# A change to a kernel

A Trainium2 kernel in raw Bass. Each change is traced through the code before it is run; then its result is given, and at the end why.

## The inputs

From the reference program:

~~~python
D_MODEL = 1024
BATCH = 1
SEQ = 256
DEPTH = 2
DEC_BATCH = 8
DEC_SEQ = 1
PAST_LEN = 2048
PAGE_SIZE = 128
N_AB = (DEPTH + 1) // 2
N_C = DEPTH // 2
MIX_WIDTH = D_MODEL
RWKV_WIDTH = MIX_WIDTH // 2
RWKV_HEAD_DIM = 64
RWKV_HEADS = RWKV_WIDTH // RWKV_HEAD_DIM
DECAY_LORA = 64
AAA_LORA = 64
GATE_LORA = 128
RWKV_SPLITS = (RWKV_WIDTH, 2 * RWKV_WIDTH, 3 * RWKV_WIDTH, 3 * RWKV_WIDTH + DECAY_LORA, 3 * RWKV_WIDTH + DECAY_LORA + AAA_LORA)
RWKV_PROJ = 3 * RWKV_WIDTH + DECAY_LORA + AAA_LORA + GATE_LORA
HGRN_WIDTH = MIX_WIDTH - RWKV_WIDTH
HGRN_EXPAND = 128
HGRN_HEADS = HGRN_WIDTH // HGRN_EXPAND
HGRN_PROJ = 4 * HGRN_WIDTH
AB_PROJ = RWKV_PROJ + HGRN_PROJ
SSM_INNER = 2 * D_MODEL
SSM_HEAD_DIM = 64
SSM_HEADS = SSM_INNER // SSM_HEAD_DIM
SSM_STATE = 128
SSM_GROUPS = 4
SSM_HPG = SSM_HEADS // SSM_GROUPS
CONV_WIDTH = 4
CONV_DIM = SSM_INNER + 2 * SSM_GROUPS * SSM_STATE
SSM_PROJ = SSM_INNER + CONV_DIM + SSM_HEADS
CHUNK = 64
PEER_HEADS = 8
PEER_TOPK = 16
~~~

The reference program's inputs, by name, type and shape:

~~~text
x_prompt: float32 [1, 256, 1024]
x_sample: float32 [8, 1, 1024]
state_rwkv_shift: float32 [1, 8, 1792]
state_rwkv: float32 [1, 8, 8, 64, 64]
state_hgrn: float32 [1, 8, 4, 128, 128]
state_ssm: float32 [1, 8, 32, 64, 128]
state_conv: float32 [1, 8, 3, 3072]
norm_mix: float32 [2, 1024]
norm_ffn: float32 [2, 1024]
norm_final: float32 [1024]
ab_w_in: float32 [1, 1024, 3840]
ab_w_out: float32 [1, 1024, 1024]
rwkv_mu: float32 [1, 1792]
rwkv_w0: float32 [1, 512]
rwkv_w_up: float32 [1, 64, 512]
rwkv_a0: float32 [1, 512]
rwkv_a_up: float32 [1, 64, 512]
rwkv_g_up: float32 [1, 128, 512]
rwkv_k_k: float32 [1, 512]
rwkv_k_a: float32 [1, 512]
rwkv_r_k: float32 [1, 8, 64]
rwkv_gn_w: float32 [1, 512]
rwkv_gn_b: float32 [1, 512]
hgrn_lower_bounds: float32 [1, 512]
hgrn_norm_w: float32 [1, 128]
ssm_w_in: float32 [1, 1024, 5152]
ssm_conv_w: float32 [1, 4, 3072]
ssm_conv_b: float32 [1, 3072]
ssm_dt_bias: float32 [1, 32]
ssm_a_log: float32 [1, 32]
ssm_d: float32 [1, 32]
ssm_norm_w: float32 [1, 2048]
ssm_w_out: float32 [1, 2048, 1024]
peer_w_q: float32 [2, 1024, 2048]
peer_sub_keys: float32 [2, 2, 8, 128, 128]
peer_u: float32 [2, 16384, 1024]
peer_v: float32 [2, 16384, 1024]
~~~

## The kernel

This version passes the check below. Parts that the changes do not touch are left out, as marked.

~~~python
from contextlib import ExitStack
import concourse.bass as bass
from concourse import mybir
F32 = mybir.dt.float32
F32R = mybir.dt.float32r
BF16 = mybir.dt.bfloat16
U32 = mybir.dt.uint32
ACT = mybir.ActivationFunctionType
ALU = mybir.AluOpType
AX_X = mybir.AxisListType.X
P = 128
D_MODEL = 1024
# ... lines 13 to 20 left out
        self.sem = nc.alloc_semaphore(name)
        self.at = 0
    def inc(self, ins, by=1):
        ins.then_inc(self.sem, by)
        self.at += by
        return self.at
# ... lines 27 to 64 left out
    def sb(self, ctx, name, shape, dt=F32):
        self.names += 1
        return ctx.enter_context(self.nc.sbuf_tensor(f"{name}_{self.names}", shape, dt))[:]
# ... lines 68 to 84 left out
    core.ident = core.sb(ctx, "ident", [P, P])
    core.ones = core.sb(ctx, "ones", [P, P])
    core.index_row = core.sb(ctx, "index_row", [P, P])
    core.index2 = core.sb(ctx, "index2", [P, P, 2], BF16)
    core.ident_bf = core.sb(ctx, "ident_bf", [P, P], BF16)
    core.sample_token = core.sb(ctx, "sample_token", [SAMPLE_ROWS, DEC], BF16)
    core.sample_head = core.sb(ctx, "sample_head", [SAMPLE_ROWS, PEER_HEADS], BF16)
# ... lines 92 to 109 left out
def rms_norm(core, x, weight, out, hi=None, lo=None, room=None):
# ... lines 111 to 116 left out
        half = KC // 2
# ... lines 118 to 173 left out
class Ring:
# ... lines 175 to 178 left out
        self.room, self.halves = core.shared(ctx, "weights_halves", [P, 2, RING, D_MODEL], F32R)
# ... lines 180 to 193 left out
    def make_hi(self, act, end):
        for n in range(self.next_hi, min(end, len(self.sources))):
# ... lines 196 to 199 left out
            act.copy(self.halves[:, 0, slot, :], self.raw[:, slot, :]).then_inc(self.hi_made, 1)
            self.next_hi = n + 1
    def make_lo(self, pool, end):
        for n in range(self.next_lo, min(end, len(self.sources))):
            slot = n % RING
            pool.wait_ge(self.hi_made, n + 1)
            pool.tensor_tensor(self.halves[:, 1, slot, :], self.raw[:, slot, :],
                               self.halves[:, 0, slot, :].bitcast(F32), ALU.subtract).then_inc(self.lo_made, 1)
# ... lines 208 to 214 left out
        last = len(rhs) - 1
        for half, side in ((0, 0), (0, 1), (1, 0)):
# ... lines 217 to 225 left out
def project(core, first, n, rhs_hi, rhs_lo, dst, parts=1, residual=False, beside=None, ahead=True):
# ... lines 227 to 276 left out
SETS = 2 * PEER_HEADS
# ... lines 278 to 328 left out
        last = dve.max(top[:, 0:8], values)
# ... lines 330 to 333 left out
        last = dve.match_replace(values, top[:, 0:8], values, LOWEST)
    link(last)
    for values, top, index in rows:
        last = dve.max(top[:, 8:16], values)
    link(last)
    for values, top, index in rows:
        last = dve.max_index(index[:, 8:16], top[:, 8:16], values)
# ... lines 341 to 365 left out
    for half in range(2):
        link(dve.tensor_tensor(c.hit, c.rank_f[:, half].unsqueeze(3).broadcast_to(shape), steps, ALU.is_equal))
        link(dve.tensor_tensor(c.hit, c.ids[:, :, half, :].unsqueeze(2).broadcast_to(shape), c.hit, ALU.mult))
        with core.nc.allow_low_precision(reason="one integer below 128 and zeros"):
# ... lines 370 to 379 left out
def peer(core, x, norm_w, sub_keys, first):
# ... lines 381 to 384 left out
    with ExitStack() as ctx:
# ... lines 386 to 397 left out
        rms_norm(core, x, norm_w, room.take([P, KC, T]), h_hi, h_lo, room=room)
# ... lines 399 to 427 left out
        with nc.Block() as block:
# ... lines 429 to 438 left out
            def _(pe):
# ... lines 440 to 464 left out
                for j in range(KEYS):
                    bank = (SETS + j) % RING
# ... lines 467 to 524 left out
            def _(act):
# ... lines 526 to 549 left out
                for j in range(KEYS):
                    bank = projected[(SETS + j) % RING]
# ... lines 552 to 663 left out
HALVES = SEQ // P
CHUNK = 64
CHUNKS = SEQ // CHUNK
RWKV_TILES = 4
# ... lines 668 to 706 left out
def sum_features(core, weights, src, banks, n, start=0, width=T):
# ... lines 708 to 712 left out
def head_norm(core, ones, o, scale, eps, finish, centre=False):
# ... lines 714 to 754 left out
AB_ORDER = [12, 13, 4, 5, 6, 7, 0, 1, 2, 3] + list(range(8, 12)) + list(range(14, AB_TILES))
LORA_BANKS = 5
def ab_project(core, d, first, par, mask, lora, gup, shift, p, last_rows, h_hi, h_lo, w, temp):
# ... lines 758 to 760 left out
    hidden, work, rate, key_scale, diff = (temp[name] for name in ("hidden", "work", "rate", "key_scale", "diff"))
    decay, grow, before, logs = (temp["logs4"][:, n] for n in range(4))
# ... lines 763 to 767 left out
    with ExitStack() as ctx:
# ... lines 769 to 773 left out
        inc = lambda name, ins: counts[name].inc(ins)
        sem = lambda name: counts[name].sem
        lora_bank = lambda n: lora_banks[n % LORA_BANKS][:, 0:T]
        with nc.Block() as block:
# ... lines 778 to 791 left out
            def _(pe):
                def small(n, weights, rhs):
# ... lines 794 to 873 left out
            def _(dve):
                link = Link(dve, core.dve_done)
                def mix(at):
                    u, bank = AB_ORDER[at], banks[at % RING]
# ... lines 878 to 926 left out
def rwkv_prompt(core, mask, w, out, state_out, aside):
# ... lines 928 to 930 left out
    with ExitStack() as ctx:
# ... lines 932 to 1057 left out
        with ExitStack() as ps:
            four = core.ring.scratch()[:, 0:4 * 512].rearrange("p (n f) -> p n f", n=4)
            state, grown = (four[:, n].rearrange("p (a j) -> p a j", a=RWKV_TILES) for n in (0, 1))
# ... lines 1061 to 1070 left out
            with nc.Block() as block:
                @block.tensor
                def _(pe):
                    for c in range(CHUNKS):
# ... lines 1075 to 1078 left out
                        for tile in range(RWKV_TILES):
                            pe.matmul(b_rhs[at, tile * P:(tile + 1) * P], ar[:, tile, half, 0, at], state[:, tile, :],
                                      start=True, stop=False, skip_group_check=True)
                            for hp in range(2):
                                cols = slice(tile * P + 64 * hp, tile * P + 64 * hp + 64)
                                last = pe.matmul(b_rhs[at, cols], quad[:, combo_of[hp, tile, half], 2, at],
                                                 toks[:, v_tok, half, cols], start=False, stop=hp == 1,
                                                 skip_group_check=True)
# ... lines 1087 to 1139 left out
def rwkv_sample(core, mask, w, out, state_in, state_out):
    nc = core.nc
    wide = [P, RWKV_TILES, DEC, 64]
    with ExitStack() as ctx:
        state = core.sb(ctx, "state", wide)
        new = core.sb(ctx, "new", wide)
        work = core.sb(ctx, "work", wide)
        values = core.sb(ctx, "values", wide)
        decay = core.sb(ctx, "decay", [P, RWKV_TILES, DEC])
# ... lines 1149 to 1177 left out
        with nc.Block() as block:
            @block.vector
            def _(dve):
                link = Link(dve, core.dve_done)
                for tile in range(RWKV_TILES):
                    dve.tensor_tensor(work[:, tile], got(reads[tile]), sample("b")[:, tile], ALU.mult)
                    last = dve.tensor_tensor(values[:, tile], got(spread[tile]), sample("key")[:, tile], ALU.mult)
                link(last)
                link(dve.tensor_tensor(new, new, work, ALU.subtract))
                link(dve.tensor_tensor(new, new, values, ALU.add))
                dve.tensor_tensor(work, new, mixed(0), ALU.mult)
        with nc.Block() as block:
            @block.tensor
            def _(pe):
                for tile in range(RWKV_TILES):
                    pe.matmul(reads[tile][:, :], core.block_ones, flat(work, tile), start=True, stop=True)
# ... lines 1194 to 1217 left out
HGRN_TILES = 4
LEVELS = 7
SMALLEST_LOG = 1.0842021724855044e-19
def hgrn_prompt(core, mask, values, q, key, logs, out, state_out, sample_reads):
    nc = core.nc
    flat = lambda a: a.rearrange("p t n -> p (t n)")
    with ExitStack() as ctx:
        att = core.sb(ctx, "att", [P, HALVES, HGRN_TILES, P])
        with ExitStack() as local:
# ... lines 1227 to 1229 left out
            masked = core.sb(local, "masked", [P, 2, HALVES, HGRN_TILES, P])
# ... lines 1231 to 1239 left out
            with nc.Block() as block:
                @block.vector
                def _(dve):
                    def gaps(level):
                        w = 1 << level
                        if level >= 2:
                            dve.wait_ge(core.tile_evicted.sem, scaled0 + level - 1)
                        g = flat(logs).rearrange("p (n j) -> p n j", j=2 * w)
                        to = gap[:, level % 2, :].rearrange("p (n j) -> p n j", j=2 * w)
                        middle = g[:, :, w - 1:w].broadcast_to((P, HGRN_TILES * SEQ // (2 * w), w))
                        dve.tensor_tensor(to[:, :, 0:w], middle, g[:, :, 0:w], ALU.subtract)
                        core.dve_done.inc(dve.tensor_tensor(to[:, :, w:2 * w], g[:, :, w:2 * w], middle, ALU.subtract))
# ... lines 1252 to 1263 left out
                    def cover(level, to, which):
# ... lines 1265 to 1268 left out
                        for half in range(HALVES):
                            last = dve.tensor_tensor(to[:, half], banks[2 * slot + half][:, :].rearrange(
                                "p (a j) -> p a j", a=4), which.broadcast_to((P, 4, P)), ALU.mult)
                        core.part_multiplied.inc(last)
                    gaps(0)
                    cover(-1, att, core.ident.unsqueeze(1))
                    gaps(1)
                    for level in range(LEVELS):
                        scale(level)
                        if level + 2 < LEVELS:
                            gaps(level + 2)
# ... lines 1280 to 1284 left out
                def _(act):
                    for level in range(LEVELS):
                        act.wait_ge(core.dve_done.sem, gap0 + level + 1)
                        core.act_done.inc(act.activation(gap[:, level % 2, :], gap[:, level % 2, :], ACT.Exp))
                @block.tensor
                def _(pe):
                    for n in range(LEVELS + 1):
# ... lines 1292 to 1295 left out
                        for half in range(HALVES):
# ... lines 1297 to 1315 left out
        decay = core.sb(ctx, "decay", [P, HGRN_TILES, SEQ])
        late = core.sb(ctx, "late", [P, HGRN_TILES, SEQ])
        toks = core.sb(ctx, "toks", [P, 2, HALVES, 512])
        state = core.sb(ctx, "state", [P, HGRN_TILES, P])
        halves = lambda a: a.rearrange("p t (h j) -> p (t h) j", h=HALVES)
        with nc.Block() as block:
            @block.vector
            def _(dve):
                g = halves(logs)
                dve.tensor_tensor(halves(late), g[:, :, P - 1:P].broadcast_to((P, 8, P)), g, ALU.subtract)
        with nc.Block() as block:
            @block.scalar
            def _(act):
                act.activation(decay, logs, ACT.Exp)
                act.activation(late, late, ACT.Exp)
        with nc.Block() as block:
            @block.vector
            def _(dve):
                dve.tensor_tensor(late, late, key, ALU.mult)
                dve.tensor_tensor(q, q, decay, ALU.mult)
        turned = core.banks(ctx, "turned", 4)
        done0 = core.pe_done.at
        with nc.Block() as block:
            @block.tensor
            def _(pe):
                for kind, src in enumerate((values, late)):
                    for half in range(HALVES):
# ... lines 1343 to 1354 left out
        with nc.Block() as block:
            @block.tensor
            def _(pe):
                for half in range(HALVES):
# ... lines 1359 to 1363 left out
                for half in range(HALVES):
                    if half:
                        pe.wait_ge(core.dve_done.sem, first_state + 1)
                    for tile in range(HGRN_TILES):
# ... lines 1368 to 1370 left out
                        if half:
                            last = pe.matmul(b_out[half][:, cols], state[:, tile, :], q[:, tile, half * P:(half + 1) * P],
# ... lines 1373 to 1375 left out
            def _(dve):
                dve.wait_ge(core.pe_done.sem, done0 + 1)
                core.dve_done.inc(dve.tensor_copy(state, b_state[0][:, :].rearrange("p (a j) -> p a j", a=4)))
                dve.wait_ge(core.pe_done.sem, done0 + 4)
                for tile in range(HGRN_TILES):
                    dve.scalar_tensor_tensor(state[:, tile, :], state[:, tile, :], decay[:, tile, SEQ - 1:SEQ],
                                             b_state[1][:, tile * P:(tile + 1) * P], ALU.mult, ALU.add)
            @block.scalar
            def _(act):
                for half in range(HALVES):
# ... lines 1386 to 1388 left out
        with nc.Block() as block:
            @block.sync
            def _(sp):
                core.stored.inc(sp.dma_start(state_out, state), 16)
                sp.wait_ge(core.stored.sem, core.stored.at)
def hgrn_sample(core, values, q, key, forget, state, state_out):
    nc = core.nc
    wide = [P, HGRN_TILES, DEC, P]
    with ExitStack() as ctx:
        work = core.sb(ctx, "work", wide)
        each = lambda a: a.unsqueeze(3).broadcast_to(tuple(wide))
        with ExitStack() as ps:
            banks = core.banks(ps, "spread", 8)
            done0 = core.pe_done.at
            with nc.Block() as block:
                @block.tensor
                def _(pe):
                    for n in range(8):
                        for s in range(4 * n, 4 * n + 4):
                            last = pe.matmul(banks[n][:, (s % 4) * P:(s % 4 + 1) * P],
                                             values[:, s // DEC, s % DEC:s % DEC + 1].broadcast_to((P, P)),
# ... lines 1410 to 1412 left out
                def _(dve):
                    core.wait_loads(dve)
                    link = Link(dve, core.dve_done)
                    link(dve.tensor_tensor(state, state, each(forget), ALU.mult))
                    for n in range(8):
                        dve.wait_ge(core.pe_done.sem, done0 + n + 1)
                        tile, b = n // 2, 4 * (n % 2)
                        last = dve.tensor_tensor(work[:, tile, b:b + 4, :], banks[n][:, :].rearrange(
                            "p (b v) -> p b v", b=4), each(key)[:, tile, b:b + 4, :], ALU.mult)
                    link(last)
                    dve.tensor_tensor(state, state, work, ALU.add)
    with nc.Block() as block:
        @block.sync
        def _(sp):
            core.stored.inc(sp.dma_start(state_out, state), 16)
    def reads(pe, bank, n):
        for s in range(4 * n, 4 * n + 4):
            pe.matmul(bank[:, s:s + 1], state[:, s // DEC, s % DEC, :], q[:, s // DEC, s % DEC:s % DEC + 1],
# ... lines 1431 to 1436 left out
def hgrn(core, par, mask, p, out, state_in, prompt_state, sample_state):
# ... lines 1438 to 1440 left out
    with ExitStack() as ctx:
# ... lines 1442 to 1445 left out
        small = core.sb(ctx, "small", [P, 3, HGRN_TILES, DEC])
        sample_states = core.sb(ctx, "sample_states", [P, HGRN_TILES, DEC, P])
        with ExitStack() as local:
            logf = core.sb(local, "logf", prompt)
            bound = core.sb(local, "bound", [P, 4, HGRN_TILES])
            with nc.Block() as block:
# ... lines 1452 to 1455 left out
                def _(act):
                    act.copy(q, p[:, 14:18, 0:SEQ])
                    act.copy(small[:, 0], p[:, 14:18, SEQ:T])
                @block.vector
                def _(dve):
                    dve.tensor_tensor(bound[:, 0], par("bound"), par("bound"), ALU.subtract)
            with nc.Block() as block:
                @block.scalar
                def _(act):
                    act.activation(bound[:, 1], bound[:, 0], ACT.Exp)
            with nc.Block() as block:
                @block.vector
                def _(dve):
# ... lines 1469 to 1471 left out
                    link(dve.tensor_tensor(bound[:, 2], bound[:, 0], bound[:, 0], ALU.subtract))
# ... lines 1473 to 1478 left out
                    dve.tensor_scalar(small[:, 1], forget[:, :, SEQ:T], -1.0, 1.0, ALU.mult, ALU.add)
                    dve.tensor_copy(small[:, 2], forget[:, :, SEQ:T])
# ... lines 1481 to 1491 left out
        reads = hgrn_sample(core, p[:, 22:26, SEQ:T], small[:, 0], small[:, 1], small[:, 2], sample_states, sample_state)
# ... lines 1493 to 1501 left out
def mixer_ab(core, x, d, norm, first):
    nc = core.nc
    with ExitStack() as ctx:
# ... lines 1505 to 1514 left out
        core.block_ones = mask[:, MASK_BLOCKS, :]
        with ExitStack() as local:
            w = {name: core.sb(local, name, [P, RWKV_TILES, T]) for name in ("logw", "gate", "kk", "b", "bonus")}
            w["ar"] = core.sb(local, "ar", [P, RWKV_TILES, HALVES, 2, P])
# ... lines 1519 to 1521 left out
            with ExitStack() as inner:
# ... lines 1523 to 1525 left out
                for name in ("work", "rate", "key_scale"):
# ... lines 1527 to 1549 left out
HEADS = 32
# ... lines 1551 to 1565 left out
ROWS = 3 * HEADS
CONV_BANKS = 5
STACK = 2 * HEADS + DEC
def mixer_ssm(core, x, d, norm, first):
    nc = core.nc
    with ExitStack() as ctx:
        causal = core.sb(ctx, "causal", [P, 1, P])
# ... lines 1573 to 1578 left out
        with ExitStack() as local:
            c = core.sb(local, "c", [P, CONV_TILES, T])
            s = {"log_sum": core.sb(local, "log_sum", [ROWS, SEQ]),
                 "log_parts": core.sb(local, "log_parts", [ROWS, SEQ], BF16),
                 "pick": core.sb(local, "pick", [ROWS, HEADS]),
                 "pick_bf": core.sb(local, "pick_bf", [ROWS, HEADS], BF16),
                 "expand": core.sb(local, "expand", [ROWS, INNER], BF16),
                 "end_diagonal": core.sb(local, "end_diagonal", [HEADS, HALVES, HEADS]),
                 "a_all": core.sb(local, "a_all", [P, DEC, HEADS])}
# ... lines 1588 to 1590 left out
            with ExitStack() as inner:
# ... lines 1592 to 1597 left out
                with nc.Block() as block:
                    @block.sync
                    def _(sp):
                        for at in range(0, ROWS, HEADS):
                            core.load(sp, w_dt[:, :, at:at + HEADS], d["ssm_w_dt"])
                            core.load(sp, heads[at:at + HEADS, 0:2], d["ssm_heads"])
                        core.load(sp, rows, d["conv_in"])
                        core.load(sp, params, d["ssm_params"])
                        core.load(sp, causal, d["masks"][:, MASK_CAUSAL:MASK_CAUSAL + 1, :])
# ... lines 1607 to 1614 left out
            ssm_scan(core, d, causal, par, c, xdt, s, states, z, y, c_mask)
# ... lines 1616 to 1620 left out
def ssm_project(core, d, first, par, h, h_hi, h_lo, scan, z, c, rows, next_rows, tails, w_dt, heads, s, xdt, states,
# ... lines 1622 to 1625 left out
    log_sum, log_parts, end_diagonal = s["log_sum"], s["log_parts"], s["end_diagonal"]
    with ExitStack() as ctx:
# ... lines 1628 to 1633 left out
        a_diagonal = core.sb(ctx, "a_diagonal", [HEADS, DEC, HEADS])
        banks = core.banks(ctx, "projected", 8)
        small, spread = banks[CONV_BANKS], banks[CONV_BANKS + 1:8]
# ... lines 1637 to 1640 left out
        inc = lambda name, ins: counts[name].inc(ins)
        sem = lambda name: counts[name].sem
        with nc.Block() as block:
# ... lines 1644 to 1653 left out
            def _(pool):
                pool.wait_ge(core.loaded.sem, loads0)
                for j in range(TAPS - 1):
                    w = par("conv_w")[:, j * CONV_TILES:(j + 1) * CONV_TILES].unsqueeze(2)
                    last = pool.tensor_tensor(term[:, j], rows[:, :, j, :], w.broadcast_to((P, CONV_TILES, DEC)), ALU.mult)
# ... lines 1659 to 1661 left out
                inc("term_made", pool.tensor_tensor(
                    term[:, 0], term[:, 0], par("conv_b").unsqueeze(2).broadcast_to((P, CONV_TILES, DEC)), ALU.add))
# ... lines 1664 to 1667 left out
            def _(pe):
                pe.wait_ge(core.loaded.sem, loads0)
                for m in range(SSM_TILES):
# ... lines 1671 to 1679 left out
                    if m == 0:
                        for k in range(KC):
                            last = pe.matmul(small[0:ROWS, 0:T], w_dt[:, k, :], h[:, k, :], start=k == 0, stop=k == KC - 1)
                        inc("dt_summed", last)
                    if m == 25:
                        pe.wait_ge(sem("a_placed"), 1)
                        inc("a_spread", pe.matmul(small[:, 0:DEC * HEADS], core.ones[0:HEADS, :],
# ... lines 1687 to 1696 left out
            def _(act):
# ... lines 1698 to 1701 left out
                act.activation(heads[:, 2:3], heads[:, 1:2], ACT.Exp)
                ring.make_hi(act, first + RING)
                for m in range(SSM_TILES):
                    ring.make_hi(act, min(first + m + RING, end))
                    if m == 2:
                        act.wait_ge(sem("size_made"), 1)
                        inc("size_exp", act.activation(rest[:, 0:SEQ], rest[:, 0:SEQ], ACT.Exp, scale=-1.0))
                        inc("size_exp", act.activation(a, a, ACT.Exp, scale=-1.0))
                    if m == 16:
                        act.wait_ge(sem("log_made"), 1)
                        inc("a_made", act.activation(a, log_a[:, SEQ:T], ACT.Exp))
                    if m == 27:
                        act.wait_ge(sem("a_spread"), 1)
                        inc("a_ready", act.copy(s["a_all"], small[:, 0:DEC * HEADS].rearrange("p (b h) -> p b h", b=DEC)))
# ... lines 1716 to 1718 left out
                    bank = banks[m % CONV_BANKS]
                    if m < CONV_TILES:
                        act.activation(c[:, m, 0:SEQ], bank[:, 0:SEQ], ACT.Identity, bias=par("conv_b", m),
                                       scale=par("conv_w", (TAPS - 1) * CONV_TILES + m))
                        act.copy(tails[:, m, :], bank[:, SEQ - TAPS + 1:SEQ])
                        inc("evicted", act.copy(next_rows[:, m, TAPS - 2, :], bank[:, SEQ:T]))
                    else:
                        inc("evicted", act.activation(z[:, m - CONV_TILES, :], bank[:, 0:T], ACT.Silu))
            @block.vector
            def _(dve):
# ... lines 1729 to 1746 left out
                dve.tensor_copy(s["expand"].rearrange("p (h v) -> p h v", h=HEADS),
                                s["pick_bf"].unsqueeze(2).broadcast_to((ROWS, HEADS, 64)))
                dve.wait_ge(core.loaded.sem, loads0)
                dve.wait_ge(sem("dt_summed"), 1)
                link(dve.tensor_scalar(log_a, small[0:ROWS, 0:T], heads[:, 0:1], None, ALU.add))
# ... lines 1752 to 1784 left out
                for n, (parts, whole, left) in enumerate(((log_parts, log_sum, rest[:, 0:SEQ]), (dt_parts, dt, rest))):
                    mid, low = slice(HEADS, 2 * HEADS), slice(2 * HEADS, ROWS)
                    link(dve.tensor_copy(parts, whole))
                    link(dve.tensor_tensor(left, whole, parts, ALU.subtract))
# ... lines 1789 to 1791 left out
                    link(dve.tensor_tensor(left[low], left[low], parts[low], ALU.subtract))
                    link(dve.tensor_copy(parts[low], left[low]))
                    conv(14 + 2 * n)
                for half in range(HALVES):
                    at = half * P + P - 1
                    last = dve.tensor_scalar(end_diagonal[:, half, :], core.ident[0:HEADS, 0:HEADS],
                                             log_sum[0:HEADS, at:at + 1], None, ALU.mult)
# ... lines 1799 to 1802 left out
                inc("a_placed", dve.tensor_tensor(
                    a_diagonal, a[0:HEADS].unsqueeze(2).broadcast_to((HEADS, DEC, HEADS)),
                    core.ident[0:HEADS, 0:HEADS].unsqueeze(1).broadcast_to((HEADS, DEC, HEADS)), ALU.mult))
# ... lines 1806 to 1816 left out
def ssm_scan(core, d, causal, par, c, xdt, s, states, z, y, c_mask):
    nc, ring = core.nc, core.ring
    log_sum, log_parts, expand, end_diagonal, a_all = (
        s[name] for name in ("log_sum", "log_parts", "expand", "end_diagonal", "a_all"))
    pick, pick_bf = s["pick"], s["pick_bf"]
    squares = xdt
    room = Room(ring.scratch())
    x_late = room.take([P, HALVES, INNER])
    b_tok = room.take([P, HALVES, 512])
    inside = room.take([P, HALVES, GROUPS, P])
    halves = [slice(0, P), slice(P, 2 * P)]
    with ExitStack() as own:
        x_tok = core.sb(own, "x_tok", [P, HALVES, INNER])
        x_stack = core.sb(own, "x_stack", [STACK, INNER], F32R)
# ... lines 1831 to 1841 stand in the diff
        columns_hi = stack_room.bitcast(F32R)
        banks = core.banks(own, "scan", 8)
        outer, row_banks, y_bank, wide, reading = banks[0:2], banks[2:4], banks[4], banks[5], banks[6]
# ... lines 1845 to 1851 stand in the diff
        inc = lambda name, ins: counts[name].inc(ins)
        sem = lambda name: counts[name].sem
        stored0 = core.stored.at
        loaded0 = [k.at - 16 for k in core.state_loaded]
        jobs = [(x_tok, half, q, xdt, 4 * q) for half in range(HALVES) for q in range(4)]
        jobs += [(b_tok, half, 0, c, 16) for half in range(HALVES)]
        job_bank = lambda n: (y_bank, wide, reading)[n % 3]
        with nc.Block() as block:
            @block.sync
            def _(sp):
                for b in range(DEC):
                    sp.wait_ge(sem("updated"), GROUPS * (b + 1))
                    core.state_stored[b % SSM_SLOTS].inc(
                        sp.dma_start(d["ssm_sample"][:, b, :], states[:, b % SSM_SLOTS, :]), 16)
                    if b >= 1 and b - 1 + SSM_SLOTS < DEC:
                        n = b - 1 + SSM_SLOTS
                        sp.wait_ge(core.state_stored[n % SSM_SLOTS].sem, 16 * (n // SSM_SLOTS))
                        sp.wait_ge(sem("token_out"), n - SSM_SLOTS + 1)
# ... lines 1870 to 1872 left out
                core.stored.inc(sp.dma_start(d["ssm_prompt"], state), 16)
            @block.tensor
            def _(pe):
                for half in range(HALVES):
                    pe.transpose(small[:, half * HEADS:(half + 1) * HEADS], log_sum[0:HEADS, halves[half]],
                                 core.ident[0:HEADS, 0:HEADS])
                inc("ends_spread", pe.matmul(small[:, 64:64 + HALVES * HEADS], core.ones[0:HEADS, :],
                                             end_diagonal.rearrange("p a h -> p (a h)"), start=True, stop=True))
                for n, (dst, half, q, src, at) in enumerate(jobs):
                    if n >= 3:
                        pe.wait_ge(sem("late_made"), n - 2)
                    for i in range(4):
                        last = pe.transpose(job_bank(n)[:, i * P:(i + 1) * P], src[:, at + i, halves[half]], core.ident)
                    inc("tok_turned", last)
                    if n == 3:
                        for half in range(HALVES):
                            for g in range(GROUPS):
                                last = pe.matmul(row_banks[half][:, g * P:(g + 1) * P], c[:, 16 + g, halves[half]],
                                                 c[:, 20 + g, halves[half]], start=True, stop=True)
                        inc("cb_made", last)
                pe.wait_ge(sem("upper_made"), 2)
                pe.wait_ge(sem("stack_made"), 1)
# ... lines 1895 to 1901 left out
                def spread(b, g):
                    n = GROUPS * b + g
                    if n >= 2:
                        pe.wait_ge(sem("updated"), n - 1)
                    if g == 0:
                        pe.wait_ge(sem("b_masked"), b + 1)
                    inc("outer_made", pe.matmul(outer[g % 2][:, :], b_masked[:, b % 2, g * P:(g + 1) * P],
                                                x_stack[:, g * 512:(g + 1) * 512], start=True, stop=True))
                def outputs(b, g):
                    pe.wait_ge(sem("updated"), GROUPS * b + g + 1)
                    last = pe.matmul(reading[0:GROUPS * DEC, :], c_mask[:, g, b, :],
                                     states[:, b % SSM_SLOTS, g * 512:(g + 1) * 512],
                                     start=b == 0 and g == 0, stop=b == DEC - 1 and g == GROUPS - 1,
                                     skip_group_check=True)
                    if g == GROUPS - 1:
                        inc("token_out", last)
# ... lines 1918 to 1930 stand in the diff
                        pe.wait_ge(sem("carry_used"), g + 1)
                    elif g:
                        pe.wait_ge(sem("state_ended"), g)
                    else:
                        pe.wait_ge(sem("tok_copied"), len(jobs))
                        pe.wait_ge(sem("late_made"), 8)
                    inc("state_added", pe.matmul(wide[:, :], b_tok[:, half, g * P:(g + 1) * P],
                                                 x_late[:, half, g * 512:(g + 1) * 512], start=True, stop=True))
                def grow(g):
# ... lines 1940 to 1943 left out
                    for i in range(4):
                        at = (4 * g + i) * P
                        last = pe.matmul(small[:, i * P:(i + 1) * P], expand[:, at:at + P], log_parts[:, halves[1]],
                                         start=True, stop=True)
                    inc("grow_made", last)
                def outcome(n):
                    half, g = work[n]
# ... lines 1951 to 1955 left out
                    for h in range(8):
                        last = pe.matmul(y_bank[64 * (h % 2):64 * (h % 2) + 64, (h // 2) * P:(h // 2 + 1) * P],
                                         x_tok[:, half, (8 * g + h) * 64:(8 * g + h + 1) * 64], decay[:, n % 2, h, :],
                                         start=True, stop=True)
                    inc("y_made", last)
                def carry(g):
                    pe.wait_ge(sem("state_begun"), g + 1)
                    for tile in range(4 * g, 4 * g + 4):
                        last = pe.matmul(wide[:, (tile % 4) * P:(tile % 4 + 1) * P], state[:, tile * P:(tile + 1) * P],
                                         c[:, 20 + g, halves[1]], start=True, stop=True)
# ... lines 1966 to 1969 left out
                for n, (half, g) in enumerate(work):
                    if n + 1 < len(work):
# ... lines 1972 to 1984 left out
                pe.wait_ge(sem("read_copied"), 1)
                pe.wait_ge(sem("grow_exp"), GROUPS)
                for i in range(4):
                    last = pe.transpose(small[:, 32 * i:32 * i + 32], read_rows[:, i * P:(i + 1) * P],
                                        core.ident[0:GROUPS * DEC, 0:GROUPS * DEC])
                inc("read_turned", last)
            @block.scalar
            def _(act):
                def mask_token(b):
                    if b >= 2:
                        act.wait_ge(sem("outer_made"), GROUPS * (b - 1))
                    inc("b_masked", act.activation(b_masked[:, b % 2, :], b_stack, ACT.Copy, scale=pick[0:STACK, b:b + 1]))
                def square(g):
                    at = slice(4 * g, 4 * g + 4)
                    act.wait_ge(sem("gated"), g + 1)
                    inc("squared", act.activation(squares[:, at, 0:SEQ], y[:, at, 0:SEQ], ACT.Square))
                act.wait_ge(core.stored.sem, stored0)
                act.wait_ge(sem("late_ready"), 1)
                inc("late_exp", act.activation(late, late, ACT.Exp))
                inc("late_exp", act.activation(last_end, last_end, ACT.Exp))
                act.wait_ge(sem("stack_cleared"), 1)
                act.copy(columns_hi[:, 0:16, 0:DEC], xdt[:, :, SEQ:T])
                inc("upper_made", act.copy(columns_hi[:, 16:20, 0:DEC], c[:, 16:20, SEQ:T]))
                act.copy(columns_hi[:, 16:20, HEADS:HEADS + DEC], c[:, 16:20, SEQ:T])
                inc("upper_made", act.copy(columns_hi[:, 0:16, 2 * HEADS:STACK], xdt[:, :, SEQ:T]))
                for n, (dst, half, q, src, at) in enumerate(jobs):
                    act.wait_ge(sem("tok_turned"), n + 1)
                    inc("tok_copied", act.copy(dst[:, half, q * 512:(q + 1) * 512], job_bank(n)[:, :]))
                for q in range(5):
                    act.wait_ge(sem("row_turned"), q + 1)
                    to = x_stack[:, q * 512:(q + 1) * 512] if q < 4 else b_stack
                    inc("row_copied", act.copy(to, outer[q % 2][0:STACK, :]))
                act.wait_ge(sem("row_copied"), 5)
                mask_token(0)
                mask_token(1)
# ... lines 2020 to 2027 stand in the diff
                            act.wait_ge(sem("y_copied"), 2 * g - 2)
                        inc("grow_exp", act.activation(grown[:, g % 2, :], small[:, :], ACT.Exp))
                        if g:
                            square(g - 1)
                act.wait_ge(sem("token_out"), DEC)
                inc("read_copied", act.copy(read_rows, reading[0:GROUPS * DEC, :]))
                square(GROUPS - 1)
                act.wait_ge(sem("gated"), GROUPS + 1)
                inc("squared", act.activation(squares[:, :, SEQ:T], y[:, :, SEQ:T], ACT.Square))
            @block.gpsimd
            def _(pool):
                def add_up(g):
                    at = 4 * g
                    pool.wait_ge(sem("squared"), g + 1)
                    inc("paired", pool.tensor_tensor(squares[:, at:at + 2, 0:SEQ], squares[:, at:at + 2, 0:SEQ],
                                                     squares[:, at + 2:at + 4, 0:SEQ], ALU.add))
                    pool.wait_ge(sem("paired"), g + 1)
                    inc("summed", pool.tensor_tensor(squares[:, at, 0:SEQ], squares[:, at, 0:SEQ],
                                                     squares[:, at + 1, 0:SEQ], ALU.add))
                pool.wait_ge(core.stored.sem, stored0)
                for n, (half, g) in enumerate(work):
                    b, slot = n, n % SSM_SLOTS
                    pool.wait_ge(core.state_loaded[slot].sem, loaded0[slot] + 16 * (b // SSM_SLOTS + 1))
                    s = states[:, slot, :].rearrange("p (h v) -> p h v", h=HEADS)
                    inc("decayed", pool.tensor_tensor(
                        s, s, a_all[:, b, :].unsqueeze(2).broadcast_to((P, HEADS, 64)), ALU.mult))
                    pool.wait_ge(sem("gaps_exp"), n + 1)
                    inc("weighted", pool.tensor_tensor(decay[:, n % 2], decay[:, n % 2],
                                                       inside[:, half, g:g + 1, :].broadcast_to((P, 8, P)), ALU.mult))
                    if half == 0 and g:
                        add_up(g - 1)
                add_up(GROUPS - 1)
                pool.wait_ge(sem("squared"), GROUPS + 1)
                groups = squares[:, :, SEQ:T].rearrange("p (g i) b -> p g i b", g=GROUPS)
                inc("paired", pool.tensor_tensor(groups[:, :, 0:2], groups[:, :, 0:2], groups[:, :, 2:4], ALU.add))
                pool.wait_ge(sem("paired"), GROUPS + 1)
                inc("summed", pool.tensor_tensor(groups[:, :, 0], groups[:, :, 0], groups[:, :, 1], ALU.add))
            @block.vector
# ... lines 2066 to 2081 stand in the diff
                        dve.wait_ge(sem("outer_made"), GROUPS * b + g + 1)
                        s = states[:, b % SSM_SLOTS, g * 512:(g + 1) * 512]
                        inc("updated", dve.tensor_tensor(s, outer[g % 2][:, :], s, ALU.add))
                def begin_state(g):
                    dve.wait_ge(sem("state_added"), 2 * g + 1)
                    inc("state_begun", dve.tensor_copy(state[:, g * 512:(g + 1) * 512], wide[:, :]))
                def scale_state(g):
                    heads = state[:, g * 512:(g + 1) * 512].rearrange("p (h v) -> p h v", h=8)
                    inc("end_scaled", dve.tensor_tensor(
                        heads, heads, last_end[:, 8 * g:8 * g + 8].unsqueeze(2).broadcast_to((P, 8, 64)), ALU.mult))
                def end_state(g):
                    s = state[:, g * 512:(g + 1) * 512]
# ... lines 2094 to 2096 left out
                def gate(g):
# ... lines 2098 to 2103 left out
                    inc("gated", dve.tensor_tensor(y[:, at, 0:SEQ], y[:, at, 0:SEQ], z[:, at, 0:SEQ], ALU.mult))
                def finish(n):
                    half, g = work[n]
                    to = y[:, 4 * g:4 * g + 4, halves[half]]
# ... lines 2108 to 2110 left out
                        dve.wait_ge(sem("grow_exp"), g + 1)
                        inc("carry_used", dve.tensor_tensor(carried, wide[:, :], carried, ALU.mult))
                        dve.wait_ge(sem("carry_used"), g + 1)
                    dve.wait_ge(sem("y_made"), n + 1)
                    if half:
                        inc("y_copied", dve.tensor_tensor(to, four(y_bank[:, :]), four(carried), ALU.add))
                    else:
                        inc("y_copied", dve.tensor_copy(to, four(y_bank[:, :])))
# ... lines 2119 to 2127 stand in the diff
                                  ALU.subtract)
                inc("stack_made", dve.tensor_tensor(columns_hi[:, 16:20, 2 * HEADS:STACK], c[:, 16:20, SEQ:T],
                                                    stack_room[:, 16:20, 0:DEC], ALU.subtract))
                dve.wait_ge(sem("late_exp"), 2)
                for n in range(8):
                    half, q = jobs[n][1:3]
                    dve.wait_ge(sem("tok_copied"), n + 1)
                    inc("late_made", dve.tensor_tensor(
                        x_late[:, half, q * 512:(q + 1) * 512].rearrange("p (h v) -> p h v", h=8),
                        job_bank(n)[:, :].rearrange("p (h v) -> p h v", h=8),
                        late[:, half, 8 * q:8 * q + 8].unsqueeze(2).broadcast_to((P, 8, 64)), ALU.mult))
                dve.wait_ge(sem("cb_made"), 1)
                for half in range(HALVES):
                    last = dve.tensor_tensor(inside[:, half], four(row_banks[half][:, :]),
# ... lines 2142 to 2154 stand in the diff
                        update(n + 1)
                    finish(n)
                    if half:
                        scale_state(g)
                        if g < GROUPS - 1:
                            gate(g)
                end_state(GROUPS - 1)
                gate(GROUPS - 1)
                y_sample, z_sample, skipped = y[:, :, SEQ:T], z[:, :, SEQ:T], xdt[:, :, SEQ:T]
                link(dve.tensor_tensor(skipped, c[:, 0:INNER_TILES, SEQ:T],
                                       par("skip").unsqueeze(2).broadcast_to((P, INNER_TILES, DEC)), ALU.mult))
                dve.wait_ge(sem("read_turned"), 1)
                for i in range(4):
                    last = dve.tensor_tensor(y[:, i:INNER_TILES:4, SEQ:T],
                                             small[:, 32 * i:32 * i + 32].rearrange("p (g b) -> p g b", b=DEC),
                                             xdt[:, i:INNER_TILES:4, SEQ:T], ALU.add)
                link(last)
                inc("gated", dve.tensor_tensor(y_sample, y_sample, z_sample, ALU.mult))
def ssm_out(core, par, squares, y, hi, lo, root, x, first):
# ... lines 2174 to 2176 left out
    with ExitStack() as ctx:
# ... lines 2178 to 2183 left out
        inc = lambda name, ins: counts[name].inc(ins)
        sem = lambda name: counts[name].sem
        stored0 = core.stored.at
        with nc.Block() as block:
# ... lines 2188 to 2213 left out
            def _(pool):
                def make_lo(g):
                    pool.wait_ge(sem("hi_made"), g + 1)
                    inc("lo_made", pool.tensor_tensor(lo[:, tiles(g), :], y[:, tiles(g), :],
                                                      hi[:, tiles(g), :].bitcast(F32), ALU.subtract))
# ... lines 2219 to 2319 left out
def ssm_back(r):
# ... lines 2321 to 2324 left out
    ssm = np.transpose(np.reshape(r["ssm_prompt"], (P, HEADS, 64)), (1, 2, 0))[None, None]
    s_ssm = np.transpose(np.reshape(r["ssm_sample"], (P, DEC, HEADS, 64)), (1, 2, 3, 0))[None]
# ... lines 2327 to 2329 left out
        core = Core(nc, ctx)
# ... lines 2331 to 2344 left out
        core.ring = Ring(core, ctx, sources)
# ... lines 2346 to 2382 left out
~~~

## The check

Each version is built for the chip and then run in the instruction-level simulator with its race detector on. The run must end, and the outputs must be finite and agree with the reference within bounds. A version can fail by a data race, a semaphore race, a deadlock, NaN or inf, wrong values, a read of memory that it has not written, or a refusal by the build. The simulator fills memory that was never written with NaN and refuses most reads of bytes that still belong to an earlier tile.

## Change 1, to the kernel above

~~~diff
--- before.py
+++ after.py
@@ -1831,11 +1831,13 @@
         b_stack = core.sb(own, "b_stack", [STACK, 512])
         b_masked = core.sb(own, "b_masked", [STACK, 2, 512], F32R)
         sum_tok = core.sb(own, "sum_tok", [P, HALVES, HEADS])
-        late = core.sb(own, "late", [P, HALVES, HEADS])
+        less_sum = core.sb(own, "less_sum", [P, HALVES, HEADS])
         last_end = core.sb(own, "last_end", [P, HEADS])
         grown = core.sb(own, "grown", [P, 2, 512])
         decay = core.sb(own, "decay", [P, 2, 8, P])
+        never = sum_tok.rearrange("p a h -> p (a h)").bitcast(BF16)
         state = core.sb(own, "state", [P, INNER])
+        late = state[:, 0:HALVES * HEADS].rearrange("p (a h) -> p a h", a=HALVES)
         read_rows = b_stack[0:GROUPS * DEC, :]
         columns = Room(decay.rearrange("p a h t -> p (a h t)"))
         stack_room = columns.take([P, INNER_TILES + GROUPS, STACK])
@@ -1845,7 +1847,7 @@
         small = banks[7]
         work = [(half, g) for g in range(GROUPS) for half in range(HALVES)]
         names = ("ends_spread", "cb_made", "row_turned", "row_copied", "b_masked", "tok_turned", "tok_copied", "late_ready", "late_exp",
-                 "late_made", "inside_made", "stack_cleared", "upper_made", "stack_made", "read_copied", "read_turned", "gated", "squared", "paired", "summed", "outer_made", "updated", "decayed", "token_out", "rows_made", "gaps_made",
+                 "late_made", "inside_made", "stack_cleared", "upper_made", "stack_made", "read_copied", "read_turned", "gated", "squared", "paired", "summed", "outer_made", "updated", "decayed", "token_out", "rows_made",
                  "gaps_exp", "weighted", "y_made", "y_copied", "state_added", "state_begun", "grow_made", "grow_exp",
                  "carry_made", "carry_used", "end_scaled", "state_ended")
         counts = {name: Count(nc, name) for name in names}
@@ -1918,13 +1920,16 @@
                 def log_rows(n):
                     half, g = work[n]
                     if n:
-                        pe.wait_ge(sem("gaps_made"), n)
+                        pe.wait_ge(sem("gaps_exp"), n)
                     else:
                         pe.wait_ge(sem("inside_made"), 1)
                     for h in range(8):
                         last = pe.matmul(row_banks[h // 4][:, (h % 4) * P:(h % 4 + 1) * P],
                                          pick_bf[:, 8 * g + h:8 * g + h + 1].broadcast_to((ROWS, P)),
-                                         log_parts[:, halves[half]], start=True, stop=True)
+                                         log_parts[:, halves[half]], start=True, stop=False, skip_group_check=True)
+                    for bank in row_banks:
+                        last = pe.matmul(bank[:, :], core.ident_bf, never.unsqueeze(1).broadcast_to((P, 4, P)), start=False,
+                                         stop=True, skip_group_check=True)
                     inc("rows_made", last)
                 def add(half, g):
                     if half:
@@ -2020,8 +2025,13 @@
                 for n, (half, g) in enumerate(work):
                     if 2 <= n + 1 < DEC:
                         mask_token(n + 1)
-                    act.wait_ge(sem("gaps_made"), n + 1)
-                    inc("gaps_exp", act.activation(decay[:, n % 2], decay[:, n % 2], ACT.Exp))
+                    act.wait_ge(sem("rows_made"), n + 1)
+                    if n >= 2:
+                        act.wait_ge(sem("y_made"), n - 1)
+                    for h in range(8):
+                        last = act.activation(decay[:, n % 2, h, :], row_banks[h // 4][:, (h % 4) * P:(h % 4 + 1) * P],
+                                              ACT.Exp, bias=less_sum[:, half, 8 * g + h:8 * g + h + 1])
+                    inc("gaps_exp", last)
                     if half == 0:
                         act.wait_ge(sem("grow_made"), g + 1)
                         if g >= 2:
@@ -2066,16 +2076,6 @@
             def _(dve):
                 link = Link(dve, core.dve_done)
                 four = lambda t: t.rearrange("p (a j) -> p a j", a=4)
-                def gaps(n):
-                    half, g = work[n]
-                    dve.wait_ge(sem("rows_made"), n + 1)
-                    if n >= 2:
-                        dve.wait_ge(sem("y_made"), n - 1)
-                    for h in range(8):
-                        last = dve.tensor_scalar(decay[:, n % 2, h, :],
-                                                 row_banks[h // 4][:, (h % 4) * P:(h % 4 + 1) * P],
-                                                 sum_tok[:, half, 8 * g + h:8 * g + h + 1], 0.0, ALU.subtract, ALU.min)
-                    inc("gaps_made", last)
                 def update(b):
                     dve.wait_ge(sem("decayed"), b + 1)
                     for g in range(GROUPS):
@@ -2119,9 +2119,11 @@
                 dve.wait_ge(core.stored.sem, stored0)
                 inc("stack_cleared", dve.memset(stack_room, 0.0))
                 dve.wait_ge(sem("ends_spread"), 1)
-                link(dve.tensor_copy(sum_tok, small[:, 0:64].rearrange("p (a h) -> p a h", a=HALVES)))
+                link(dve.tensor_scalar(less_sum, small[:, 0:64].rearrange("p (a h) -> p a h", a=HALVES), -1.0, None,
+                                       ALU.mult))
                 ends = small[:, 64:128].rearrange("p (a h) -> p a h", a=HALVES)
-                dve.tensor_tensor(late, ends, sum_tok, ALU.subtract)
+                dve.tensor_tensor(late, ends, less_sum, ALU.add)
+                dve.tensor_scalar(never, causal[:, 0, :], -1.0, 1e30, ALU.add, ALU.mult)
                 inc("late_ready", dve.tensor_copy(last_end, ends[:, 1]))
                 dve.wait_ge(sem("upper_made"), 1)
                 dve.tensor_tensor(columns_hi[:, 0:16, HEADS:HEADS + DEC], xdt[:, :, SEQ:T], stack_room[:, 0:16, 0:DEC],
@@ -2142,13 +2144,10 @@
                                              causal.broadcast_to((P, GROUPS, P)), ALU.mult)
                 inc("inside_made", last)
                 dve.wait_ge(sem("row_turned"), 5)
-                gaps(0)
                 update(0)
                 for n, (half, g) in enumerate(work):
                     if half == 0 and g:
                         end_state(g - 1)
-                    if n + 1 < len(work):
-                        gaps(n + 1)
                     if half == 0:
                         begin_state(g)
                     if n + 1 < DEC:
~~~

### Trace

1. The hunks in order.
 - Hunk 1: `late` becomes a view of `state[:, 0:64]`; `less_sum` [P,2,32] is new; `never` is a bf16 view of `sum_tok` (64 fp32 words, so 128 bf16).
 - Hunk 2: the count `gaps_made` goes.
 - Hunk 3: `log_rows` waits on `gaps_exp`; its eight matmuls become `stop=False`, and one extra 512-column matmul per row bank adds `never`.
 - Hunk 4: ACT reads `row_banks` directly, with bias `less_sum`, into `decay`.
 - Hunk 5: DVE `gaps` goes.
 - Hunk 6: `less_sum`, `late` and `never` are written on DVE.
 - Hunk 7: the `gaps` calls go.

2. `late` over `state`: does a state write meet a late read? DVE writes `late`, ACT exponentiates it after `late_ready`, and DVE reads it in the eight `late_made` operations after `late_exp` 2. The first printed write to the state is `begin_state(0)` on columns 0:512, after `state_added` 1. The PE issues that matmul only after `pe.wait_ge(sem("late_made"), 8)`. All eight reads are finished, so the alias closes.

3. `less_sum` and signs. `less_sum` = -1 times the turned sums. `link(...)` comes before `dve.tensor_tensor(late, ends, less_sum, ALU.add)`, giving ends minus sum as before. ACT reads `less_sum` as a [P,1] fp32 bias much later, after its `late_ready` wait. This closes.

4. `never`: (causal-1)*1e30 is 0 where causal is 1 and -1e30 where it is 0. This is finite in bf16. `sum_tok` has no other printed reader. The PE reads `never` after `inside_made`, which is a later DVE instruction in the FIFO, with waits such as `late_exp` and `late_made` between. `ident_bf` is [P,P] bf16, and the moving operand [P,4,P] has 512 columns, one bank. The identity product is never[s,t] in each of four blocks, the same orientation as `inside` times causal. Operands are legal.

5. Semaphores. Every printed `gaps_made` wait and increment is removed. For n=0 the PE waits `inside_made`. For n=1 it waits `gaps_exp` 1, so ACT has read both banks. For n=7 it waits 7. ACT iteration 0 waits `rows_made` 1; iteration 2 waits `y_made` 1, meaning outcome 0 has read decay slot 0; iteration 7 waits `y_made` 6, meaning outcome 5 has read slot 1. The first decay write also overlays `stack_room`; ACT has passed `row_turned` 5, so the column reads are over. The reuse closes.

6. Does the new PE-to-ACT loop lock? ACT iteration n needs `rows_made` n+1, and `log_rows(n)` needs `gaps_exp` n. These descend. The `mask_token` and `grow_made` waits depend on the PE loop body, whose order is partly left out. No cycle shows in the printed lines.

7. The written bits in `row_banks[0]`. Trip h=0 writes columns 0:128 with `start=True`; h=1 writes 128:256 with `start=True`; h=2 writes 256:384; h=3 writes 384:512. Is each start confined to its own columns? The Trainium skill's PSUM page says that a first-flag matmul clears the written bits of the whole 2 KiB bank in the quadrants it writes, leaving the data. All 128 partitions are written, so all four quadrants are cleared each time.
 After h=0 the bits of 0:128 are set. The start of h=1 clears them and sets 128:256. The start of h=2 clears those, and h=3 leaves only 384:512 set. Bank 1 does the same for h=4..7.

8. The added matmul is `start=False` over all 512 columns. Columns 384:512 have their bits set, so the mask is added properly. Columns 0:384 have clear bits, and a matmul without the flag overwrites there. The log rows of heads 0, 1, 2 and 4, 5, 6 of each group are replaced by 0 or -1e30. `skip_group_check=True` does not change the hardware bits. Before the change this pattern was harmless, because nothing accumulated after the starts. The printed `b_rhs` code in `rwkv_prompt` differs: each tile's accumulations follow its own start before the next start.

9. What ACT then computes. For h=0, n=0: decay[s,t] = exp(0 - sum[s]) where s<=t, instead of exp(sum[t]-sum[s]). The mask still gives exp(-1e30-sum), which is 0. The factor exp(sum[t]), which held the exponent at or below about 0, is gone. The sums are logs of decay: `late` = exp(ends-sum) and `grown` = exp(`log_parts`) treat them as negative and restarted per half of 128 tokens. So -sum[s] is positive and grows with s, for six of every eight heads. The old clamp `ALU.min` with 0.0 is gone too.

10. Finite or not? fp32 exp overflows near 88.7. Over 128 tokens this takes an average decay step of about 0.7 in any one of 24 affected heads in either half. The step is a softplus-like dt times an exponentiated per-head rate (`heads[:, 2:3]`). The parameter values are not printed, so overflow is not proved. A step of 0.7 is what a zero dt argument with a rate of 1 gives, and larger rates exceed it. Some heads passing the limit is likely. The infinity would then enter `weighted` through `inside`, and `y_made`, where inf against zero products also gives NaN.

11. Remaining places. `rows_made` is incremented by the last mask matmul, on bank 1; MATMULs complete in program order, so bank 0 is done as well. ACT reads in PSUM are legal. Space grows by 256 bytes for `less_sum` and loses 256 for `late`, so it stands.

12. Weighing. The bank-wide clear in step 7 is met on every schedule and spoils three quarters of the decay blocks. Races and deadlock find no printed support. The result is wrong in any case; the unbounded positive exponent makes an infinity the likelier first report, with finite wrong values as the alternative if all decay sums stay small. The forecast is a failure with NaN or inf.

Verdict before the run: it produces NaN or inf (chance of passing: 17 in 100).

### Result

The version produced NaN or inf.

~~~text
NonfiniteError: dt.float32@scan_139_2_set+128:[[512, 128], [1, 128]]_acted has 990 nonfinite elements, 6.04248046875%
~~~

## Trying a fix

Step 7 found it, and steps 9 and 10 the overflow. `scan_139_2` is `row_banks[0]` and `+128` is h=1, a wiped head. Of 16384 elements, 990 = 44·45/2: consistent with the last 44 partitions, each overflowing at its unmasked columns. The `start=True` on every h is the fault.

~~~diff
--- before.py
+++ after.py
@@ -1927,5 +1927,5 @@
                         last = pe.matmul(row_banks[h // 4][:, (h % 4) * P:(h % 4 + 1) * P],
                                          pick_bf[:, 8 * g + h:8 * g + h + 1].broadcast_to((ROWS, P)),
-                                         log_parts[:, halves[half]], start=True, stop=False, skip_group_check=True)
+                                         log_parts[:, halves[half]], start=h % 4 == 0, stop=False, skip_group_check=True)
                     for bank in row_banks:
                         last = pe.matmul(bank[:, :], core.ident_bf, never.unsqueeze(1).broadcast_to((P, 4, P)), start=False,
~~~

Only h=0 and h=4 now clear a bank. The next three heads find clear bits, overwrite their own columns and set them, so the mask adds everywhere: unmasked exponents are at most about zero, masked ones about -1e30. No count or space changes. The run stopped early, so the left-out order of the PE loop against ACT's new waits could still hide a deadlock; the printed waits descend, which makes that less likely. Chance of passing: 88 in 100.

The patched version passed the check.

The patched version passed, so the start pattern was the fault and the patch cures it; it was not run on a chip. It adds no wait and gives up no part of the change. The deadlock that the text on the fix left open, because of left-out PE lines, did not appear in the simulator. `b_rhs` in `rwkv_prompt` needs no mending: each tile's accumulation ends before the next start.

## Why change 1 failed

The Trainium skill's PSUM page gives the rule: the start flag clears written bits over the whole bank in the quadrants written, and leaves the data. Before the change each head was complete in one matmul, so cleared bits cost nothing.

A chip would be harmed as well: the skill page measured this clear and overwrite on trn2, with no error raised. The chip was not run.

The trace in hindsight. The forecast was right. Step 7 decided it: "leaves only 384:512 set"; steps 8 and 9 drew the overwrite and the positive exponent. One slip, in step 4: "waits such as `late_exp` and `late_made` between" is false for DVE, which increments `late_made`; its printed waits there are `upper_made`, `late_exp`, `tok_copied` and `cb_made`. The closing of that step stands.

Step 10 rested on unprinted parameter values and guessed at the overflow; the result settles it. The check stopped at the activation, before the infinity could "enter `weighted`". Step 6 rested on left-out PE lines; the patched version, which keeps that wait pattern, shows no deadlock in the simulator.

To carry over. When a matmul without the start flag is added across several column blocks of one PSUM bank, track the written bits after every earlier start: each clears the whole bank in its quadrants, so after a start on every block only the last block still accumulates and the others are overwritten.
